# A change to a kernel

A Trainium2 kernel in raw Bass. Each change is traced through the code before it is run; then its result is given, and at the end why.

## The inputs

From the reference program:

~~~python
D_MODEL = 1024
BATCH = 1
SEQ = 256
DEPTH = 2
N_MIXERS = 4
EPS = 1e-6
Q_BLOCK = 128
CHUNK = 128
MLA_HEADS = 8
MLA_NOPE = 128
MLA_ROPE = 64
MLA_V = 128
MLA_Q_LORA = 384
MLA_KV_LORA = 256
ROPE_THETA = 10000.0
DIFF_HEADS = 8
DIFF_HD = D_MODEL // (2 * DIFF_HEADS)
MLSTM_HEADS = 8
MLSTM_QK = D_MODEL // 2 // MLSTM_HEADS
MLSTM_V = D_MODEL // MLSTM_HEADS
RET_HEADS = D_MODEL // 256
RET_QK = 256
RET_V = 2 * D_MODEL // RET_HEADS
FFN_HIDDEN = 2816
CONV_W = 3
DEPTH_2 = 1
ATT_HEADS = 8
ATT_HEAD_DIM = 128
ATT_WIDTH = ATT_HEADS * ATT_HEAD_DIM
MOBA_BLOCK = 256
MOBA_TOPK = 3
Q_CHUNK = 128
ROPE_THETA_2 = 500000.0
ROPE_DIM = ATT_HEAD_DIM // 4
GDN_HEADS = 8
GDN_KDIM = 128
GDN_VDIM = 128
GDN_KWIDTH = GDN_HEADS * GDN_KDIM
GDN_VWIDTH = GDN_HEADS * GDN_VDIM
CONV_WIDTH = 4
GDN_CHUNK = 64
NEG = -1e30
IN_COLS = int(sum(IN_SPLITS))
IN_OFFSETS = [int(o) for o in np.cumsum(IN_SPLITS)[:-1]]
_drawn_inputs = setup_inputs
def setup_inputs(seed=0):
    out = dict(first_inputs(seed))
    for name, value in second_inputs(seed + 1).items():
        if name != "x":
            out[name + "_2"] = value
    return out
def setup_inputs(seed=0):
    import zlib
    import numpy as np
    out = dict(_drawn_inputs(seed))
    spreads = {}
    factors = {'ffn_conv_b': 3.934, 'diff_subln_g': 4.383, 'gdn_norm_w_2': 3.041, 'post_norm_w_2': 2.798}
    for name, (base, spread) in spreads.items():
        noise = np.random.default_rng([zlib.crc32(name.encode()), seed]).standard_normal(out[name].shape)
        drawn = base * np.exp(spread * noise) if base else spread * noise
        out[name] = __import__('jax').numpy.asarray(drawn.astype(out[name].dtype))
    for name, factor in factors.items():
        out[name] = (out[name] * factor).astype(out[name].dtype)
    return out
~~~

## The kernel

This version passes the check below. Parts that the changes do not touch are left out, as marked.

~~~python
from contextlib import ExitStack
import math
import numpy as np
import concourse.bass as bass
from concourse import mybir
F32 = mybir.dt.float32
F32R = mybir.dt.float32r
ALU = mybir.AluOpType
ACT = mybir.ActivationFunctionType
AX = mybir.AxisListType
P = 128
TOK = 256
NT = TOK // P
D = 1024
KB = D // P
EPS = 1e-6
HEADS = 8
FFN = 2816
FFN_STEPS = FFN // (2 * P)
PAIRS = HEADS // 2
MLA_QL, MLA_KVL, MLA_ROPE, MLA_NOPE = 384, 256, 64, 128
MLA_QB, MLA_KVB = MLA_QL // P, MLA_KVL // P
MLA_SCALE = (MLA_NOPE + MLA_ROPE) ** -0.5
MLA_DOWN = MLA_QL + MLA_KVL + MLA_ROPE
DIFF_SCALE = 64 ** -0.5
LAM_INIT = 0.8 - 0.6 * math.exp(-0.3)
ATT_SCALE = P ** -0.5
# ... lines 28 to 30 left out
    def __init__(self, name, widths, count, gpsimd_low=(), lagging=()):
        self.name, self.widths, self.count, self.gpsimd_low, self.lagging = name, widths, count, gpsimd_low, lagging
        self.base = {}
def phases():
    every = {k: 1024 for k in range(6)}
    four = {k: 1024 for k in range(4)}
    ph = dict(
        down_a=Phase("down_a", {k: MLA_DOWN for k in range(6)}, 1),
        down_b=Phase("down_b", {k: MLA_DOWN for k in range(2)}, 1),
        mla=Phase("mla", {0: MLA_QB * 256, 1: MLA_KVB * 256, 2: 1024}, HEADS, lagging=(2,)),
        ffn0=Phase("ffn0", every, FFN_STEPS, (3,), (5,)),
        diff=Phase("diff", {k: 1024 for k in (2, 0, 1, 3)}, HEADS, (1, 3), (3,)),
        ffn1=Phase("ffn1", every, FFN_STEPS, (3,), (5,)),
# ... lines 44 to 49 left out
    used = dict.fromkeys(range(6), 0)
# ... lines 51 to 57 left out
    ph["att"].after, ph["out"].after = [ph["out"]], []
    return ph
# ... lines 60 to 67 stand in the diff
NVEC = sum(w for _, w in VEC.values())
FIRST_VEC = VEC["conv"][0]
# ... lines 70 to 72 left out
for _n, _w in (("ident", P), ("upper", P), ("strict_lower", P), ("level1", P), ("level1_t", P),
               ("levels", LEVELS * P), ("ones", P), ("causal", 3 * P), ("dist", NT * TOK),
               ("mla_cos", NT * MLA_ROPE), ("mla_sin", NT * MLA_ROPE), ("mla_rot", TOK),
               ("att_cos", NT * 2 * ROT), ("att_sin", NT * 2 * ROT)):
    _const(_n, _w)
NCONST = sum(w for _, w in CONST.values())
def constants():
    c = np.zeros((P, NCONST), np.float32)
    def put(name, a):
        o, w = CONST[name]
        c[:, o:o + w] = np.asarray(a, np.float32).reshape(P, w)
# ... lines 84 to 112 left out
def lay_out(a):
# ... lines 114 to 116 left out
    def put(name, x):
        o, w = VEC[name]
        v[:, o:o + w] = np.asarray(x).reshape(P, w)
# ... lines 120 to 127 stand in the diff
    put("gdn_gain", channels(f["gdn_norm_w_2"][0]))
    put("conv", f["conv_w_2"][0].reshape(4, 3, HEADS, P).transpose(3, 2, 1, 0))
    taps = np.concatenate([f["ffn_conv_w"], f["ffn_conv_b"][:, None]], 1)
    put("ffn_conv", taps.reshape(2, 4, 2, FFN_STEPS, 2, P).transpose(5, 0, 3, 4, 2, 1))
    slopes = 2.0 ** (-8.0 * np.arange(1, HEADS + 1) / HEADS)
    put("slope", np.broadcast_to(-slopes / DIFF_SCALE, (P, HEADS)))
    put("dt", np.broadcast_to(np.repeat(f["dt_bias_2"][0], 2), (P, 16)))
# ... lines 135 to 145 stand in the diff
    down = np.concatenate([f["mla_w_dq"][0], f["mla_w_dkv"][0]], 1).reshape(KB, P, MLA_DOWN)
    chunks("down_a", {k: down[k:k + 1] for k in range(6)})
    chunks("down_b", {k: down[6 + k:7 + k] for k in range(2)})
    def rows(w):
# ... lines 150 to 156 left out
    for layer in range(2):
        up = f["ffn_w_up"][layer].reshape(KB, P, 2, FFN_STEPS, 2, P)
# ... lines 159 to 178 left out
def build(nc, dram, y_out):
    ph = phases()
    ctx = ExitStack()
    scope = [ctx]
    def sb(name, shape, dt=F32):
        return scope[-1].enter_context(nc.sbuf_tensor(name, shape, dt))
# ... lines 185 to 188 left out
    def sem(name):
        return ctx.enter_context(nc.semaphore(name))
    def sems(prefix, names):
        return {n: sem(f"{prefix}_{n}") for n in names.split()}
    raw = [sb(f"raw{k}", [P, 1024]) for k in range(5)]
    high = [sb(f"high{k}", [P, 1024], F32R) for k in range(5)]
    low = [sb(f"low{k}", [P, 1024], F32R) for k in range(5)]
# ... lines 196 to 209 stand in the diff
    open_scope()
    raw.append(sb("raw5", [P, 1024]))
# ... lines 212 to 218 stand in the diff
    def vcol(name, at=0, width=None):
        o, w = VEC[name]
        if isinstance(at, int):
# ... lines 222 to 227 stand in the diff
        return ap.unsqueeze(1).to_broadcast([P, n, ap.shape[1]])
    landed = [sem(f"landed{k}") for k in range(6)]
    high_done = [sem(f"high_done{k}") for k in range(6)]
    low_done = [sem(f"low_done{k}") for k in range(6)]
    used = [sem(f"used{k}") for k in range(6)]
    def load(sp, p, k, i):
        n, w = p.base[k] + i, p.widths[k]
        src = dram[f"w_{p.name}_{k}"]
        if not (isinstance(n, int) and n == 0):
            sp.wait_ge(low_done[k], n)
        at = slice(i * P, (i + 1) * P) if isinstance(i, int) else bass.ds(i * P, P)
# ... lines 239 to 251 left out
    def refill(split, p, k, i):
        if not (isinstance(i, int) and i == p.count - 1):
            return split(p, k, i + 1)
        for q in p.after:
            if k in q.widths:
                return split(q, k, 0)
# ... lines 258 to 264 left out
    def lo_of(eng, is_gpsimd=False):
        return lambda p, k, i: split_low(eng, is_gpsimd, p, k, i)
    def chunk_ready(pe, p, k, i):
        pe.wait_ge(low_done[k], p.base[k] + i + 1)
    def mm3(pe, out, lhs, rhs, start, stop):
        pe.matmul(out, lhs[0], rhs[0], start=start, stop=False)
        pe.matmul(out, lhs[0], rhs[1], start=False, stop=False)
        return pe.matmul(out, lhs[1], rhs[0], start=False, stop=stop)
    def both(h, l, *at):
# ... lines 274 to 296 stand in the diff
        def __call__(self, ins):
            ins.then_inc(self.s, 1)
            self.k += 1
            assert self.k <= self.per
            self.eng.wait_ge(self.s, self.at + self.k)
    def over(eng, count, body, peel_end=1):
        body(0)
        with eng.Fori(1, count - peel_end) as i:
            body(eng.snap(i))
# ... lines 306 to 315 stand in the diff
                act.wait_ge(*turned(bank))
            if p >= banks:
                act.wait_ge(s["xl"], base + p - banks + 1)
            act.activation(h, src, ACT.Copy, scale=gain).then_inc(s["xh"], 1)
    def evac_split_dve(dve, items, base, s):
# ... lines 321 to 401 stand in the diff
    ckh, ckl = sb("ckh", [P, MLA_KVB, TOK], F32R), sb("ckl", [P, MLA_KVB, TOK], F32R)
    rope_pad = sb("rope_pad", [P, NT, P])
# ... lines 404 to 409 left out
    oh, ol = sb("oh", [P, TOK], F32R), sb("ol", [P, TOK], F32R)
    def down_pe(pe):
        for b in range(KB):
# ... lines 413 to 419 stand in the diff
                last = mm3(pe, acc[:, 2 + t, 0:320], x, wslot(k, MLA_QL, MLA_DOWN), b == 0, b == KB - 1)
            last.then_inc(used[k], 1)
        pe.wait_ge(m["cn"], 4)
        pe.wait_ge(m["rope_k"], 3)
        for src, bank, half in ((0, 0, 0), (1, 0, 1), (2, 1, 0), (3, 1, 1), (4, 2, 0), (5, 2, 1)):
# ... lines 425 to 427 left out
            if half:
                last.then_inc(m["turned"], 1)
    latent = sb("latent", [P, NT, 5 * P])
    def latent_items():
        def item(src, bank, half):
            h, l, gain = ((cqh, cql, vcol("q_gain", src, 1)) if src < 3 else (ckh, ckl, vcol("kv_gain", src - 3, 1)))
# ... lines 434 to 436 left out
    def down_act(act):
        split = hi_of(act)
# ... lines 439 to 443 left out
        for t in range(NT):
            act.activation(hn[:, t, MLA_QL:MLA_QL + MLA_KVL], acc[:, 2 + t, 0:MLA_KVL], ACT.Square,
                           accum_out=stat[:, 6 + t:7 + t]).then_inc(m["sq"], 1)
# ... lines 447 to 459 left out
    def down_dve(dve):
        split = lo_of(dve)
# ... lines 462 to 464 left out
        dve.tensor_tensor(mean[:, 4:8], stat[:, 4:8], vcol("norm_scale", 0, 4), ALU.mult).then_inc(m["mean"], 1)
        dve.wait_ge(m["mean"], 1)
        dve.tensor_scalar(mean[:, 4:8], mean[:, 4:8], EPS, None, ALU.add).then_inc(m["mean"], 1)
# ... lines 468 to 472 left out
        dve.tensor_tensor(rope_pad[:, :, MLA_ROPE:P], rope_a[:], rope_b[:], ALU.add).then_inc(m["rope_k"], 1)
        dve.wait_ge(m["root"], 1)
        for t in range(NT):
            dve.tensor_scalar(latent[:, t, 0:MLA_QL], acc[:, t, 0:MLA_QL], stat[:, 12 + t:13 + t], None, ALU.mult).then_inc(m["cn"], 1)
            dve.tensor_scalar(latent[:, t, MLA_QL:5 * P], acc[:, 2 + t, 0:MLA_KVL], stat[:, 14 + t:15 + t], None,
                              ALU.mult).then_inc(m["cn"], 1)
        for k in range(2):
            refill(split, ph["down_b"], k, 0)
        evac_split_dve(dve, latent_items(), 0, m)
        first_of_next(split, ph["down_b"])
    def down_pool(pool):
        pool.wait_ge(m["mean"], 2)
        pool.tensor_tensor(stat[:, 12:16], mean[:, 4:8], power[:, 0:4], ALU.pow).then_inc(m["root"], 1)
    def mla_pe(pe):
        def queries_keys(j):
            chunk_ready(pe, ph["mla"], 0, j)
            chunk_ready(pe, ph["mla"], 1, j)
            if isinstance(j, int) and j == 0:
                pe.wait_ge(m["xl"], 5)
# ... lines 492 to 495 left out
            project_t(pe, W[0][:, TOK:2 * TOK], 1, 256, 0, (ckh, ckl), MLA_KVB).then_inc(m["qk"], 1)
# ... lines 497 to 541 left out
        with pe.Fori(2, HEADS - 1) as r:
            head(pe.snap(r))
# ... lines 544 to 550 stand in the diff
            act.wait_ge(m["qk"], j + 1)
            act.activation(q_sb[:], W[0][:, 0:TOK], ACT.Copy)
            act.activation(k_sb[:], W[0][:, TOK:2 * TOK], ACT.Copy).then_inc(h["qkev"], 1)
        def head(i):
# ... lines 555 to 557 left out
            for t in range(NT):
                last = act.activation(prob[:, t, :], W[2][:, t * TOK:(t + 1) * TOK], ACT.Exp, bias=soft[:, 4 + t:5 + t],
                                      scale=MLA_SCALE, accum_out=soft[:, 8 + t:9 + t])
# ... lines 561 to 577 left out
        split = lo_of(dve)
# ... lines 579 to 605 left out
            dve.tensor_tensor(ol[:], W[3][:, 0:TOK], oh[:], ALU.subtract).then_inc(h["ol"], 1)
# ... lines 607 to 614 left out
    hh = [sb(f"hh{j}", [P, TOK], F32R) for j in range(2)]
    hl = [sb(f"hl{j}", [P, TOK], F32R) for j in range(2)]
    def ffn_pe(pe, layer):
        p = (ph["ffn0"], ph["ffn1"])[layer]
        done = layer * FFN_STEPS
        def up(j, i):
            for gate, bank in ((1, 2 * j), (0, 2 * j + 1)):
                chunk_ready(pe, p, bank, i)
                if not (isinstance(i, int) and i + done == 0):
                    pe.wait_ge(f[j]["g_tap"] if gate else f[j]["v_tap"], 2 * (i + done))
                first = isinstance(i, int) and i == 0 and j == 0 and gate
                project_t(pe, W[bank][:, 0:TOK], bank, arriving=2 * layer + 1 if first else None).then_inc(used[bank], 1)
        def down(j, i, start=False, stop=False):
            chunk_ready(pe, p, 4 + j, i)
            pe.wait_ge(f[j]["hl"], i + done + 1)
            rows_out(pe, 4 + j, hh[j], hl[j], start, stop).then_inc(used[4 + j], 1)
        def step(i):
            up(0, i)
            if not (isinstance(i, int) and i == 0):
# ... lines 634 to 641 stand in the diff
    def ffn_act(act, layer):
        p = (ph["ffn0"], ph["ffn1"])[layer]
        done = layer * FFN_STEPS
        split = hi_of(act)
        def block(j, i, between):
            late = j == 1 and isinstance(i, int) and i == FFN_STEPS - 1
            for value in range(2):
                bank, s = 2 * j + value, f[j]
                act.wait_ge(used[bank], p.base[bank] + i + 1)
                if value and not (isinstance(i, int) and i + done == 0):
                    act.wait_ge(s["h32"], i + done)
                act.activation((cg, cv)[value][j][:], W[bank][:, 0:TOK], ACT.Identity,
                               scale=ffn_taps(layer, i, j, value, 1, 0),
                               bias=ffn_taps(layer, i, j, value, 3, 0)).then_inc((s["g_mid"], s["v_mid"])[value], 1)
                if not late:
                    refill(split, p, bank, i)
            act.wait_ge(f[j]["g_tap"], 2 * (i + done) + 2)
            act.activation(gelu[j][:], cg[j][:], ACT.Gelu_apprx_tanh).then_inc(f[j]["gelu"], 1)
            act.wait_ge(f[j]["h32"], i + done + 1)
            if not (isinstance(i, int) and i + done == 0):
                act.wait_ge(used[4 + j], used_before(i, j))
            act.activation(hh[j][:], h32[j][:], ACT.Copy).then_inc(f[j]["hh"], 1)
            if late:
                for bank in (2 * j, 2 * j + 1):
                    refill(split, p, bank, i)
            between()
        def used_before(i, j):
            return p.base[4 + j] + i
# ... lines 670 to 677 stand in the diff
        p = (ph["ffn0"], ph["ffn1"])[layer]
        done = layer * FFN_STEPS
        split = lo_of(dve)
        def block(j, i):
            last_step = isinstance(i, int) and i == FFN_STEPS - 1
            for value in range(2):
                bank, s = 2 * j + value, f[j]
                mid, tap, c = (s["g_mid"], s["v_mid"])[value], (s["g_tap"], s["v_tap"])[value], (cg, cv)[value][j]
                dve.wait_ge(mid, i + done + 1)
                dve.scalar_tensor_tensor(c[:, 1:TOK], W[bank][:, 0:TOK - 1], ffn_taps(layer, i, j, value, 0, 0),
                                         c[:, 1:TOK], ALU.mult, ALU.add).then_inc(tap, 1)
                dve.wait_ge(tap, 2 * (i + done) + 1)
                dve.scalar_tensor_tensor(c[:, 0:TOK - 1], W[bank][:, 1:TOK], ffn_taps(layer, i, j, value, 2, 0),
                                         c[:, 0:TOK - 1], ALU.mult, ALU.add).then_inc(tap, 1)
                if not (j and last_step):
                    refill(split, p, bank, i)
# ... lines 694 to 703 stand in the diff
            refill(split, p, 4, i)
        over(dve, FFN_STEPS, step)
        refill(split, p, 5, FFN_STEPS - 1)
    def ffn_pool(pool, layer):
        p = (ph["ffn0"], ph["ffn1"])[layer]
        done = layer * FFN_STEPS
        split = lo_of(pool, True)
        def hidden(j, i):
            s = f[j]
            pool.wait_ge(s["gelu"], i + done + 1)
            pool.wait_ge(s["v_tap"], 2 * (i + done) + 2)
# ... lines 715 to 718 left out
            pool.tensor_tensor(hl[j][:], h32[j][:], hh[j][:], ALU.subtract).then_inc(s["hl"], 1)
        def step(i):
            hidden(0, i)
            if not (isinstance(i, int) and i == 0):
                refill(split, p, 5, i - 1)
            refill(split, p, 0, i)
            refill(split, p, 1, i)
            hidden(1, i)
            refill(split, p, 2, i)
            refill(split, p, 3, i)
            refill(split, p, 4, i)
            if isinstance(i, int) and i == FFN_STEPS - 1:
                first_of_next(split, p)
# ... lines 732 to 743 left out
        dve.tensor_scalar(sub[:], vcol("sub_gain"), 1.0 - LAM_INIT, None, ALU.mult)
# ... lines 745 to 755 left out
    def diff_pe(pe):
# ... lines 757 to 760 left out
        def values(j):
# ... lines 762 to 764 left out
            project_t(pe, W[1][:, 0:TOK], 2).then_inc(used[2], 1)
# ... lines 766 to 770 left out
        def turn_result(i):
            pe.wait_ge(d["on"], i + 1)
            for t in range(NT):
                last = pe.transpose(W[3][:, t * P:(t + 1) * P], onorm[:, t, :], ident)
            last.then_inc(d["ot"], 1)
# ... lines 776 to 783 stand in the diff
            pe.wait_ge(h["qkev"], i + 1 + DIFF_SEEN)
# ... lines 785 to 827 left out
        split = hi_of(act)
# ... lines 829 to 876 left out
        split = lo_of(dve)
# ... lines 878 to 894 left out
            dve.scalar_tensor_tensor(ol[:], W[3][:, 0:TOK], sub[:], oh[:], ALU.mult, ALU.subtract).then_inc(h["ol"], 1)
# ... lines 896 to 942 left out
        split = lo_of(pool, True)
        def result_root(i):
            pool.wait_ge(d["ms"], i + 1)
            pool.tensor_tensor(stat[:, 12:14], mean[:, 4:6], power[:, 0:2], ALU.pow).then_inc(d["root"], 1)
# ... lines 947 to 964 left out
    z_ = sems("z", "pe act dve")
# ... lines 966 to 969 left out
    gdn_gain = sb("gdn_gain", [P, 1])
    obh, obl = sb("obh", [P, HEADS, TOK], F32R), sb("obl", [P, HEADS, TOK], F32R)
# ... lines 972 to 978 stand in the diff
                last = mm3(pe, W[0][:, t * 16:(t + 1) * 16], (xh[:, b, t * P:(t + 1) * P], xl[:, b, t * P:(t + 1) * P]),
                           wslot(4, b * 16, (b + 1) * 16), b == 0, b == KB - 1)
        last.then_inc(used[4], 1)
# ... lines 982 to 988 left out
    def gates_act(act):
        act.wait_ge(z_["dve"], 1)
        act.activation(gate["th"][:], W[0][:, 0:32].rearrange("p (t x) -> p x t", t=NT)[:, 0:8, :], ACT.Tanh,
                       scale=0.5).then_inc(z_["act"], 1)
# ... lines 993 to 1014 left out
        dve.scalar_tensor_tensor(gate["sp"][:], gate["z"][:], 0.0, gate["ln"][:], ALU.max, ALU.add).then_inc(z_["dve"], 1)
# ... lines 1016 to 1020 left out
        dve.tensor_scalar(gdn_gain[:], vcol("gdn_gain"), 0.5, None, ALU.mult).then_inc(z_["dve"], 1)
# ... lines 1022 to 1030 left out
    e_ = sems("e", "turned turned_v sums cums tv grown sq mean root tk back backev dd exp lu be kk mk mt mtev init_g bm init_v "
              "xm tt x t f1 f1ev f2 f2ev f3 f3ev f4 osq oss om oroot on ot o32 oh ol chain")
    tanh_ = [sb(f"tanh{x}", [P, TOK]) for x in range(4)]
    open_scope()
    conv = [sb(f"conv{x}", [P, TOK]) for x in range(3)]
# ... lines 1036 to 1039 left out
    mean8, root8, fac8 = sb("mean8", [P, 8]), sb("root8", [P, 8]), sb("fac8", [P, 8])
    sq = sb("sq", [P, 8, P])
# ... lines 1042 to 1177 left out
    def gate_at(name, j, step=1, chunk=None):
# ... lines 1179 to 1188 left out
        dve.tensor_scalar(mean8[:], ssq[:], 0.25, EPS, ALU.mult, ALU.add).then_inc(e_["mean"], 1)
# ... lines 1190 to 1221 left out
    def init_dve(dve, j):
        dve.wait_ge(e_["mtev"], j + 1)
        chain = Chain(dve, e_["init_v"], 2, j)
        chain(dve.tensor_tensor(bm[:, 1, :, :], mt[:], repeat(cst("level1_t"), 4), ALU.mult))
# ... lines 1226 to 1232 stand in the diff
            pool.wait_ge(e_["mk"], j)
        for e in range(2):
            pool.tensor_tensor(mask_e[:, e, 1, :, :], dec_u[:, 2 * e:2 * e + 2, :], repeat(cst("upper"), NT), ALU.mult)
        last = pool.tensor_tensor(dec_l[:], dec_l[:], repeat(cst("strict_lower"), 4), ALU.mult)
# ... lines 1237 to 1370 left out
        split = hi_of(act)
# ... lines 1372 to 1402 left out
        split = hi_of(act)
# ... lines 1404 to 1436 left out
        dve.tensor_tensor(ogn[:], quad(A[1]), spread(root4[:], P), ALU.mult).then_inc(e_["on"], 1)
# ... lines 1438 to 1462 left out
        split = lo_of(pool, True)
# ... lines 1464 to 1481 left out
        pool.tensor_tensor(obl[:, pair, :], og32[:], obh[:, pair, :], ALU.subtract).then_inc(e_["ol"], 1)
    def gdn_pool(pool):
        split = lo_of(pool, True)
# ... lines 1485 to 1574 left out
        split = hi_of(act)
# ... lines 1576 to 1625 left out
        split = lo_of(dve)
# ... lines 1627 to 1681 left out
    def att_pool(pool):
        split = lo_of(pool, True)
        def head(i):
# ... lines 1685 to 1691 left out
            at = slice(i, i + 1) if isinstance(i, int) else bass.ds(i, 1)
# ... lines 1693 to 1705 left out
    mgh, mgl = sb("mgh", [P, TOK], F32R), sb("mgl", [P, TOK], F32R)
    def out_pe(pe):
# ... lines 1708 to 1714 stand in the diff
                chunk_ready(pe, ph["out"], k, i)
                if not is0(i):
                    pe.wait_ge(freed[0], i + freed[1])
                project_t(pe, W[k][:, 0:TOK], k, x=x).then_inc(used[k], 1)
                if k == 1 and not is0(i):
                    add_output(i - 1, start=isinstance(i, int) and i == 1)
        pe.wait_ge(h["ol"], HEADS + ATT_SEEN)
        pe.wait_ge(t_["zs"], HEADS)
        pe.wait_ge(e_["ol"], PAIRS)
# ... lines 1724 to 1729 left out
        split = hi_of(act)
# ... lines 1731 to 1747 left out
        split = lo_of(dve)
# ... lines 1749 to 1766 left out
    def out_pool(pool):
        split = lo_of(pool, True)
        def group(i):
            refill(split, ph["out"], 0, i)
            refill(split, ph["out"], 1, i)
            if not is0(i):
                refill(split, ph["out"], 4, i - 1)
# ... lines 1774 to 1781 stand in the diff
        start_sp(sp)
# ... lines 1783 to 1792 left out
        def load_loop(p):
# ... lines 1794 to 1804 left out
            with sp.Fori(2, p.count) as r:
                i = sp.snap(r)
                order = [*prompt, *p.lagging] if late else [*prompt[:2], *p.lagging, *prompt[2:]]
# ... lines 1808 to 1829 left out
        for p in ph.values():
            if p.name == "gdn":
                load_pairs(p, ph["gdnz"])
# ... lines 1833 to 1841 stand in the diff
        pre_pe(pe, 0)
# ... lines 1843 to 1857 left out
    def _(act):
# ... lines 1859 to 1861 left out
        act.wait_ge(g["tables"], 32)
        pre_act_split(act, 0)
        for k in range(2, 6):
# ... lines 1865 to 1890 stand in the diff
        out_act(act)
# ... lines 1892 to 1928 stand in the diff
        out_dve(dve)
        post_dve(dve, 4, ph["out"], 4)
# ... lines 1931 to 1957 stand in the diff
    import concourse.bacc as bacc
# ... lines 1959 to 1961 left out
    dram = {n[3:]: nc.dram_tensor(n, a.shape, F32, kind="ExternalInput").ap() for n, a in arrays.items()}
# ... lines 1963 to 1966 left out
~~~

## The check

Each version is built for the chip and then run in the instruction-level simulator with its race detector on. The run must end, and the outputs must be finite and agree with the reference within bounds. A version can fail by a data race, a semaphore race, a deadlock, NaN or inf, wrong values, a read of memory that it has not written, or a refusal by the build. The simulator fills memory that was never written with NaN and refuses most reads of bytes that still belong to an earlier tile. The race detector takes semaphore waits and drains, with what follows from them, as order. Queue order serves between TensorE's matmuls and transposes, except in the row-tile case below; on another engine it does not order a compute instruction's write after an earlier compute instruction's read, whatever the distance. It also counts as data races, when nothing orders them, two engines on one PSUM bank and 32-partition quadrant, reads included; two matmuls from different row tiles of one tiling mode into one bank and quadrant; and two Pool instructions in which different Q7 cores both read or both write the same 16 partitions, the cores being counted from each operand's start partition. A wait on an engine's compute instruction covers its earlier compute instructions. Most reads of SBUF or PSUM bytes last written under another tensor's name are refused, padding included.

## Change 1, to the kernel above

~~~diff
--- before.py
+++ after.py
@@ -60,8 +60,8 @@
 VEC = {}
 def _vec(name, width):
     VEC[name] = (sum(w for _, w in VEC.values()), width)
-for _n, _w in (("pre_gain", 5 * KB), ("q_gain", MLA_QB), ("kv_gain", MLA_KVB), ("sub_gain", 1),
-               ("gdn_gain", 1), ("norm_scale", 8), ("conv", HEADS * 12), ("ffn_conv", 2 * FFN_STEPS * 16),
+for _n, _w in (("q_gain", MLA_QB), ("kv_gain", MLA_KVB), ("sub_gain", 1),
+               ("gdn_gain", 1), ("norm_scale", 8), ("power", 8), ("conv", HEADS * 12), ("ffn_conv", 2 * FFN_STEPS * 16),
                ("slope", HEADS), ("dt", 2 * HEADS), ("a_log", 2 * HEADS), ("lam", 256),
                ("l2_factor", 8)):
     _vec(_n, _w)
@@ -120,8 +120,6 @@
     def channels(x):
         return x.reshape(-1, P).T
     ng = f["norm_g"]
-    put("pre_gain", np.concatenate([channels(g) for g in (ng[0, 0], ng[0, 2], ng[1, 0], ng[1, 2],
-                                                          f["pre_norm_w_2"][0])], 1))
     put("q_gain", channels(f["mla_q_norm_g"][0]))
     put("kv_gain", channels(f["mla_kv_norm_g"][0]))
     put("sub_gain", channels(f["diff_subln_g"][0]))
@@ -135,11 +133,14 @@
     put("a_log", np.broadcast_to(np.repeat(f["a_log_2"][0], 2), (P, 16)))
     put("lam", np.broadcast_to(f["diff_lambda"][0].reshape(-1), (P, 256)))
     put("norm_scale", np.broadcast_to(np.array([1 / MLA_QL, 1 / MLA_QL, 1 / MLA_KVL, 1 / MLA_KVL, 0, 0, 0, 0]), (P, 8)))
+    put("power", np.full((P, 8), -0.5))
     fac = np.array([0.5 * P ** -0.5, 0.5 * P ** -0.5, 0.5, 0.5] * 2)
     put("l2_factor", np.broadcast_to(fac, (P, 8)))
     out["vec"] = v
-    out["post_gain"] = np.ascontiguousarray(np.broadcast_to(
-        np.stack([ng[0, 1], ng[0, 3], ng[1, 1], ng[1, 3], f["post_norm_w_2"][0]])[:, None], (5, P, D)))
+    post = np.stack([ng[0, 1], ng[0, 3], ng[1, 1], ng[1, 3], f["post_norm_w_2"][0]])
+    pre = np.stack([ng[0, 0], ng[0, 2], ng[1, 0], ng[1, 2], f["pre_norm_w_2"][0]])
+    out["post_gain"] = np.ascontiguousarray(np.broadcast_to(post[:, None], (5, P, D)))
+    out["pre_gain"] = np.ascontiguousarray(np.broadcast_to(pre[:, None], (5, P, D)))
     def chunks(name, parts):
         for slot, x in parts.items():
             out[f"w_{name}_{slot}"] = np.ascontiguousarray(x).reshape(x.shape[0] * P, -1)
@@ -196,14 +197,14 @@
     const = sb("const", [P, NCONST])
     vec = sb("vec", [P, NVEC])
     post_gain = sb("post_gain_sb", [P, D])
+    pre_gain = sb("pre_gain_sb", [P, D])
     hid = sb("hid", [P, NT, D])
     hn = sb("hn", [P, NT, D])
     junk = sb("junk", [P, 512])
     xh = sb("xh", [P, KB, TOK], F32R)
     xl = sb("xl", [P, KB, TOK], F32R)
-    stat = sb("stat", [P, 16])
+    stat = sb("stat", [P, 24])
     mean = sb("mean", [P, 16])
-    power = sb("power", [P, 8])
     v_sb = sb("v_sb", [P, NT, P])
     soft = sb("soft", [P, 16])
     o32 = sb("o32", [P, TOK])
@@ -212,7 +213,8 @@
     high.append(sb("high5", [P, 1024], F32R))
     low.append(sb("low5", [P, 1024], F32R))
     acc = ctx.enter_context(nc.psum_tensor("acc", [P, 4, 512], F32))
-    W = [ctx.enter_context(nc.psum_tensor(f"work{k}", [P, 512], F32)) for k in range(4)]
+    work = ctx.enter_context(nc.psum_tensor("work", [P, 4, 512], F32))
+    W = [work[:, k, :] for k in range(4)]
     def cst(name, shape=None, **dims):
         o, w = CONST[name]
         return const[:, o:o + w] if shape is None else const[:, o:o + w].rearrange(shape, **dims)
@@ -222,6 +224,7 @@
             return vec[:, o + at:o + at + (width or w)]
         return vec[:, bass.ds(at + o, width)]
     ident = cst("ident")
+    power = vcol("power")
     def spread(ap, n):
         return ap.unsqueeze(2).to_broadcast([P, ap.shape[1], n])
     def repeat(ap, n):
@@ -274,23 +277,27 @@
         return h[at], l[at]
     def wslot(k, a, b):
         return high[k][:, a:b], low[k][:, a:b]
-    SPLIT_ORDER = [0, 2, 4, 6, 1, 3, 5, 7]
     def project_t(pe, out, k, width=P, offset=0, x=None, blocks=KB, arriving=None):
         x = x or (xh, xl)
-        order = range(blocks) if arriving is None else SPLIT_ORDER
-        for n, b in enumerate(order):
-            if arriving is not None:
-                pe.wait_ge(n_["xl"], KB * arriving + max(n + 1, 5))
+        for b in range(blocks):
+            if arriving is not None and b % 4 == 0:
+                pe.wait_ge(n_["xl"], 4 * arriving + 2 + b // 2)
             o = b * width + offset
-            last = mm3(pe, out, wslot(k, o, o + P), (x[0][:, b, :], x[1][:, b, :]), n == 0, n == blocks - 1)
+            last = mm3(pe, out, wslot(k, o, o + P), (x[0][:, b, :], x[1][:, b, :]), b == 0, b == blocks - 1)
+        return last
+    def rows_of_tile(pe, t, k, oh, ol, start, stop):
+        for half in range(2):
+            c = half * 512
+            last = mm3(pe, acc[:, 2 * t + half, :], (oh[:, t * P:(t + 1) * P], ol[:, t * P:(t + 1) * P]),
+                       wslot(k, c, c + 512), start, stop)
         return last
     def rows_out(pe, k, oh, ol, start, stop):
         for t in range(NT):
-            for half in range(2):
-                c = half * 512
-                last = mm3(pe, acc[:, 2 * t + half, :], (oh[:, t * P:(t + 1) * P], ol[:, t * P:(t + 1) * P]),
-                           wslot(k, c, c + 512), start, stop)
+            last = rows_of_tile(pe, t, k, oh, ol, start, stop)
         return last
+    def rows_out_end(pe, k, oh, ol):
+        rows_of_tile(pe, 0, k, oh, ol, False, True).then_inc(q_["acc"], 1)
+        rows_of_tile(pe, 1, k, oh, ol, False, True).then_inc(used[k], 1)
     class Chain:
         def __init__(self, eng, s, per, i, seen=0):
             self.eng, self.s, self.per, self.at, self.k = eng, s, per, i * per + seen, 0
@@ -306,10 +313,10 @@
         for i in range(count - peel_end, count):
             body(i)
     g = sems("g", "x tables const")
-    n_ = sems("n", "hid sq mean root hn turned xh xl")
+    n_ = sems("n", "hid sq mean root hn turned xh xl gain")
     h = sems("h", "qkev s mx sm e p pt ptev vev pv oh ol rope roped turned turned_ev")
     DIFF_SEEN, ATT_SEEN = HEADS, 2 * HEADS
-    q_ = sems("q", "sq mean root upd gain")
+    q_ = sems("q", "acc sq mean root upd gain")
     def evac_split_act(act, items, banks, base, s, turned=None):
         for p, (src, gain, h, l, bank) in enumerate(items):
             if turned:
@@ -321,81 +328,137 @@
         for p, (src, gain, h, l, bank) in enumerate(items):
             dve.wait_ge(s["xh"], base + p + 1)
             dve.scalar_tensor_tensor(l, src, gain, h, ALU.mult, ALU.subtract).then_inc(s["xl"], 1)
-    def x_items(n):
-        out = []
-        for p in range(KB):
-            b = SPLIT_ORDER[p]
-            out.append((W[b // 2][:, (b % 2) * TOK:(b % 2 + 1) * TOK], vcol("pre_gain", n * KB + b, 1),
-                        xh[:, b, :], xl[:, b, :], b // 2))
-        return out
+    def turned(t, half):
+        return work[:, 2 * t + half, :].rearrange("p (b k) -> p b k", k=P)
+    def x_part(x, t, half):
+        return x[:, 4 * half:4 * half + 4, t * P:(t + 1) * P]
     def pre_pe(pe, n):
         for t in range(NT):
-            pe.wait_ge(n_["hn"], 2 * n + t + 1)
-            for b in range(KB):
-                last = pe.transpose(W[b // 2][:, (b % 2) * TOK + t * P:(b % 2) * TOK + (t + 1) * P],
-                                    hn[:, t, b * P:(b + 1) * P], ident)
-                if b % 2 and t == NT - 1:
-                    last.then_inc(n_["turned"], 1)
+            for half in range(2):
+                pe.wait_ge(n_["hn"], 4 * n + 2 * t + half + 1)
+                for b in range(4):
+                    at = (4 * half + b) * P
+                    last = pe.transpose(work[:, 2 * t + half, b * P:(b + 1) * P], hn[:, t, at:at + P], ident)
+                last.then_inc(n_["turned"], 1)
+    def cols(half):
+        return slice(512 * half, 512 * half + 512)
+    def pre_square(act, n, t):
+        for half in range(2):
+            if n:
+                act.wait_ge(n_["hid"], 4 * (n - 1) + 2 * t + half + 1)
+            elif half == 0:
+                act.wait_ge(g["x"], 16 * (t + 1))
+            c = cols(half)
+            act.activation(hn[:, t, c], hid[:, t, c], ACT.Square, scale=1 / 32,
+                           accum_out=stat[:, 16 + 2 * t + half:17 + 2 * t + half]).then_inc(n_["sq"], 1)
+    def pre_split_act(act, n, t):
+        for half in range(2):
+            act.wait_ge(n_["turned"], 4 * n + 2 * t + half + 1)
+            act.activation(x_part(xh, t, half), turned(t, half), ACT.Copy).then_inc(n_["xh"], 1)
+    def pre_mean(dve, n, t):
+        dve.wait_ge(n_["sq"], 4 * n + 2 * t + 2)
+        dve.tensor_scalar(mean[:, t:t + 1], stat[:, 16 + 2 * t:17 + 2 * t], stat[:, 17 + 2 * t:18 + 2 * t], EPS,
+                          ALU.add, ALU.add).then_inc(n_["mean"], 1)
+    def pre_norm(dve, n, t, half):
+        dve.wait_ge(n_["root"], 2 * n + t + 1)
+        if t == 0 and half == 0:
+            dve.wait_ge(n_["gain"], 16 * (n + 1))
+        c = cols(half)
+        dve.scalar_tensor_tensor(hn[:, t, c], hid[:, t, c], stat[:, 8 + t:9 + t], pre_gain[:, c], ALU.mult,
+                                 ALU.mult).then_inc(n_["hn"], 1)
+    def pre_split_dve(dve, n):
+        for half in range(2):
+            for t in range(NT):
+                dve.wait_ge(n_["xh"], 4 * n + 2 * t + half + 1)
+                dve.tensor_tensor(x_part(xl, t, half), turned(t, half), x_part(xh, t, half),
+                                  ALU.subtract).then_inc(n_["xl"], 1)
+    def pre_pool(pool, n, t):
+        pool.wait_ge(n_["mean"], 2 * n + t + 1)
+        pool.tensor_tensor(stat[:, 8 + t:9 + t], mean[:, t:t + 1], power[:, 0:1], ALU.pow).then_inc(n_["root"], 1)
+    def acc_ready(eng, n, t, p, k):
+        if t == 0:
+            eng.wait_ge(q_["acc"], n + 1)
+        else:
+            eng.wait_ge(used[k], p.base[k] + p.count)
+    def post_square(act, n, t, p, k):
+        acc_ready(act, n, t, p, k)
+        for half in (0, 1):
+            if half == 1:
+                act.wait_ge(q_["upd"], 4 * n + 2 * t + 1)
+            act.activation(junk[:], acc[:, 2 * t + half, :], ACT.Square, scale=1 / 32,
+                           accum_out=stat[:, 20 + 2 * t + half:21 + 2 * t + half]).then_inc(q_["sq"], 1)
+    def post_gained(dve, n, t, p, k):
+        acc_ready(dve, n, t, p, k)
+        if t == 0:
+            dve.wait_ge(q_["gain"], 16 * (n + 1))
+        for half in (1, 0):
+            if half == 0:
+                dve.wait_ge(q_["sq"], 4 * n + 2 * t + 1)
+            dve.tensor_tensor(hn[:, t, cols(half)], acc[:, 2 * t + half, :], post_gain[:, cols(half)],
+                              ALU.mult).then_inc(q_["upd"], 1)
+    def post_mean(dve, n, t):
+        dve.wait_ge(q_["sq"], 4 * n + 2 * t + 2)
+        dve.tensor_scalar(mean[:, 2 + t:3 + t], stat[:, 20 + 2 * t:21 + 2 * t], stat[:, 21 + 2 * t:22 + 2 * t], EPS,
+                          ALU.add, ALU.add).then_inc(q_["mean"], 1)
+    def post_add(dve, n, t):
+        dve.wait_ge(q_["upd"], 4 * n + 2 * t + 2)
+        dve.wait_ge(q_["root"], 2 * n + t + 1)
+        for half in range(2):
+            c = cols(half)
+            dve.scalar_tensor_tensor(hid[:, t, c], hn[:, t, c], stat[:, 10 + t:11 + t], hid[:, t, c], ALU.mult,
+                                     ALU.add).then_inc(n_["hid"], 1)
+    def post_pool(pool, n, t):
+        pool.wait_ge(q_["mean"], 2 * n + t + 1)
+        pool.tensor_tensor(stat[:, 10 + t:11 + t], mean[:, 2 + t:3 + t], power[:, 0:1], ALU.pow).then_inc(q_["root"], 1)
+    def post_act(act, n, p, k):
+        for t in range(NT):
+            post_square(act, n, t, p, k)
+    def post_dve(dve, n, p, k):
+        for t in range(NT):
+            post_gained(dve, n, t, p, k)
+            post_mean(dve, n, t)
+            post_add(dve, n, t)
     def pre_act(act, n):
         for t in range(NT):
-            if n:
-                act.wait_ge(n_["hid"], 2 * (n - 1) + t + 1)
-            elif t == 0:
-                act.wait_ge(g["x"], 16)
-            act.activation(hn[:, t, :], hid[:, t, :], ACT.Square, accum_out=stat[:, t:t + 1]).then_inc(n_["sq"], 1)
+            pre_square(act, n, t)
     def pre_act_split(act, n):
-        evac_split_act(act, x_items(n), 4, KB * n, n_, lambda bank: (n_["turned"], 4 * n + bank + 1))
+        for t in range(NT):
+            pre_split_act(act, n, t)
     def pre_dve(dve, n):
+        pre_mean(dve, n, 0)
+        pre_norm(dve, n, 0, 0)
+        pre_mean(dve, n, 1)
+        pre_norm(dve, n, 0, 1)
+        for half in range(2):
+            pre_norm(dve, n, 1, half)
+    def boundary_act(act, n, p, k):
+        post_act(act, n, p, k)
+        pre_act(act, n + 1)
+        pre_act_split(act, n + 1)
+    def boundary_dve(dve, n, p, k):
+        post_dve(dve, n, p, k)
+        pre_dve(dve, n + 1)
+        pre_split_dve(dve, n + 1)
+    def boundary_pool(pool, n):
         for t in range(NT):
-            dve.wait_ge(n_["sq"], 2 * n + t + 1)
-            dve.tensor_scalar(mean[:, t:t + 1], stat[:, t:t + 1], 1.0 / D, EPS, ALU.mult, ALU.add).then_inc(n_["mean"], 1)
-            dve.wait_ge(n_["root"], 2 * n + t + 1)
-            dve.tensor_scalar(hn[:, t, :], hid[:, t, :], stat[:, 8 + t:9 + t], None, ALU.mult).then_inc(n_["hn"], 1)
-    def pre_dve_split(dve, n):
-        evac_split_dve(dve, x_items(n), KB * n, n_)
-    def pre_pool(pool, n):
+            post_pool(pool, n, t)
         for t in range(NT):
-            pool.wait_ge(n_["mean"], 2 * n + t + 1)
-            pool.tensor_tensor(stat[:, 8 + t:9 + t], mean[:, t:t + 1], power[:, 0:1], ALU.pow).then_inc(n_["root"], 1)
-    def post_act(act, n, p, k):
-        act.wait_ge(used[k], p.base[k] + p.count)
+            pre_pool(pool, n + 1, t)
+        pool.wait_ge(q_["upd"], 4 * n + 4)
+        pool.dma_start(post_gain[:], dram["post_gain"][n + 1]).then_inc(q_["gain"], 16)
+        if n < 3:
+            pool.wait_ge(n_["hn"], 4 * n + 8)
+            pool.dma_start(pre_gain[:], dram["pre_gain"][n + 2]).then_inc(n_["gain"], 16)
+    def start_sp(sp):
         for t in range(NT):
-            if t:
-                act.wait_ge(q_["upd"], 2 * n + 1)
-            act.activation(xh[:, 4 * t:4 * t + 4, :].rearrange("p b k -> p (b k)"),
-                           acc[:, 2 * t:2 * t + 2, :].rearrange("p a b -> p (a b)"), ACT.Square,
-                           accum_out=stat[:, 2 + t:3 + t]).then_inc(q_["sq"], 1)
-    def post_dve(dve, n, p, k):
-        dve.wait_ge(q_["gain"], 16 * (n + 1))
-        dve.wait_ge(used[k], p.base[k] + p.count)
-        for t in (1, 0):
-            if t == 0:
-                dve.wait_ge(q_["sq"], 2 * n + 1)
-                dve.tensor_scalar(mean[:, 2:3], stat[:, 2:3], 1.0 / D, EPS, ALU.mult, ALU.add).then_inc(q_["mean"], 1)
-            dve.tensor_tensor(hn[:, t, :], acc[:, 2 * t:2 * t + 2, :].rearrange("p a b -> p (a b)"), post_gain[:],
-                              ALU.mult).then_inc(q_["upd"], 1)
-        dve.wait_ge(q_["sq"], 2 * n + 2)
-        dve.tensor_scalar(mean[:, 3:4], stat[:, 3:4], 1.0 / D, EPS, ALU.mult, ALU.add).then_inc(q_["mean"], 1)
-        dve.wait_ge(q_["upd"], 2 * n + 2)
-        for t in range(NT):
-            dve.wait_ge(q_["root"], 2 * n + t + 1)
-            dve.scalar_tensor_tensor(hid[:, t, :], hn[:, t, :], stat[:, 10 + t:11 + t], hid[:, t, :], ALU.mult,
-                                     ALU.add).then_inc(n_["hid"], 1)
-    def post_pool(pool, n):
-        for t in range(NT):
-            pool.wait_ge(q_["mean"], 2 * n + t + 1)
-            pool.tensor_tensor(stat[:, 10 + t:11 + t], mean[:, 2 + t:3 + t], power[:, 0:1], ALU.pow).then_inc(q_["root"], 1)
-        if n < 4:
-            pool.wait_ge(q_["upd"], 2 * n + 2)
-            pool.dma_start(post_gain[:], dram["post_gain"][n + 1]).then_inc(q_["gain"], 16)
-    def start_sp(sp):
-        sp.dma_start(hid[:], dram["x"].rearrange("(t p) d -> p t d", p=P)).then_inc(g["x"], 16)
+            sp.dma_start(hid[:, t, :], dram["x"][t * P:(t + 1) * P, :]).then_inc(g["x"], 16)
         sp.dma_start(const[:, 0:P], dram["const"][:, 0:P]).then_inc(g["tables"], 16)
         sp.dma_start(vec[:, 0:FIRST_VEC], dram["vec"][:, 0:FIRST_VEC]).then_inc(g["tables"], 16)
     def start_later_sp(sp):
         sp.dma_start(const[:, P:NCONST], dram["const"][:, P:NCONST]).then_inc(g["const"], 16)
         sp.dma_start(vec[:, FIRST_VEC:NVEC], dram["vec"][:, FIRST_VEC:NVEC]).then_inc(g["const"], 16)
     def start_pool(pool):
+        pool.dma_start(pre_gain[:], dram["pre_gain"][0]).then_inc(n_["gain"], 16)
         pool.dma_start(post_gain[:], dram["post_gain"][0]).then_inc(q_["gain"], 16)
     m = sems("m", "sq mean root cn turned xh xl krev rope_k qk")
     cqh, cql = sb("cqh", [P, MLA_QB, TOK], F32R), sb("cql", [P, MLA_QB, TOK], F32R)
@@ -413,7 +476,7 @@
             p, k = (ph["down_a"], b) if b < 6 else (ph["down_b"], b - 6)
             chunk_ready(pe, p, k, 0)
             if b == 0:
-                pe.wait_ge(n_["xl"], KB)
+                pe.wait_ge(n_["xl"], 4)
             for t in range(NT):
                 x = (xh[:, b, t * P:(t + 1) * P], xl[:, b, t * P:(t + 1) * P])
                 mm3(pe, acc[:, t, 0:MLA_QL], x, wslot(k, 0, MLA_QL), b == 0, b == KB - 1)
@@ -544,7 +607,7 @@
         head(HEADS - 1)
         chunk_ready(pe, ph["mla"], 2, HEADS - 1)
         pe.wait_ge(h["ol"], HEADS)
-        rows_out(pe, 2, oh, ol, False, True).then_inc(used[2], 1)
+        rows_out_end(pe, 2, oh, ol)
     def mla_act(act):
         split = hi_of(act)
         def take_qk(j):
@@ -634,8 +697,23 @@
                 down(1, i - 1)
             up(1, i)
             down(0, i, start=isinstance(i, int) and i == 0)
-        over(pe, FFN_STEPS, step)
-        down(1, FFN_STEPS - 1, stop=True)
+        step(0)
+        with pe.Fori(1, FFN_STEPS - 1) as r:
+            step(pe.snap(r))
+        last = FFN_STEPS - 1
+        up(0, last)
+        up(1, last)
+        down(1, last - 1)
+        for t in range(NT):
+            for j in range(2):
+                if t == 0:
+                    chunk_ready(pe, p, 4 + j, last)
+                    pe.wait_ge(f[j]["hl"], last + done + 1)
+                rows = rows_of_tile(pe, t, 4 + j, hh[j], hl[j], False, j == 1)
+                if t == 0 and j == 1:
+                    rows.then_inc(q_["acc"], 1)
+                if t == 1:
+                    rows.then_inc(used[4 + j], 1)
     def ffn_taps(layer, i, j, value, tap, lo_, hi_=None):
         at = layer * FFN_STEPS * 16 + (2 * j + value) * 4 + tap
         return vcol("ffn_conv", i * 16 + at, 1)
@@ -670,8 +748,11 @@
         def step(i):
             if isinstance(i, int) and i == FFN_STEPS - 1:
                 first_of_next(split, p)
-            block(0, i, lambda: None if isinstance(i, int) and i == 0 else refill(split, p, 5, i - 1))
-            block(1, i, lambda: refill(split, p, 4, i))
+            end = isinstance(i, int) and i == FFN_STEPS - 1
+            block(0, i, lambda: None if end or isinstance(i, int) and i == 0 else refill(split, p, 5, i - 1))
+            block(1, i, lambda: refill(split, p, 5, i - 1) if end else refill(split, p, 4, i))
+            if end:
+                refill(split, p, 4, i)
         over(act, FFN_STEPS, step)
         refill(split, p, 5, FFN_STEPS - 1)
     def ffn_dve(dve, layer):
@@ -694,10 +775,11 @@
         def step(i):
             last_step = isinstance(i, int) and i == FFN_STEPS - 1
             block(0, i)
-            if not (isinstance(i, int) and i == 0):
+            if not last_step and not (isinstance(i, int) and i == 0):
                 refill(split, p, 5, i - 1)
             block(1, i)
             if last_step:
+                refill(split, p, 5, i - 1)
                 for bank in (2, 3):
                     refill(split, p, bank, i)
                 first_of_next(split, p)
@@ -776,8 +858,10 @@
         def add_output(i):
             chunk_ready(pe, ph["diff"], 3, i)
             pe.wait_ge(h["ol"], i + 1 + DIFF_SEEN)
-            int_ = isinstance(i, int)
-            rows_out(pe, 3, oh, ol, int_ and i == 0, int_ and i == HEADS - 1).then_inc(used[3], 1)
+            if isinstance(i, int) and i == HEADS - 1:
+                rows_out_end(pe, 3, oh, ol)
+            else:
+                rows_out(pe, 3, oh, ol, isinstance(i, int) and i == 0, False).then_inc(used[3], 1)
         def head(i):
             first = isinstance(i, int) and i == 0
             more = not (isinstance(i, int) and i == HEADS - 1)
@@ -972,7 +1056,7 @@
     def flat(t):
         return t[:].rearrange("p h t -> p (h t)")
     def gates_pe(pe):
-        pe.wait_ge(n_["xl"], KB * 5)
+        pe.wait_ge(n_["xl"], 4 * 5)
         chunk_ready(pe, ph["gates"], 4, 0)
         for t in range(NT):
             for b in range(KB):
@@ -1226,7 +1310,7 @@
         chain(dve.tensor_tensor(inv[:, 1, :, :], repeat(ident, 4), bm[:, 1, :, :], ALU.subtract))
     def root_pool(pool, j):
         pool.wait_ge(e_["mean"], j + 1)
-        pool.tensor_tensor(root8[:], mean8[:], power[:], ALU.pow).then_inc(e_["root"], 1)
+        pool.tensor_tensor(root8[:], mean8[:], power, ALU.pow).then_inc(e_["root"], 1)
     def mask_pool(pool, j):
         pool.wait_ge(e_["exp"], j + 1)
         if not is0(j):
@@ -1708,7 +1792,10 @@
         def add_output(i, start=False, stop=False):
             chunk_ready(pe, ph["out"], 4, i)
             pe.wait_ge(r_["ml"], i + 1 + DVE_SEEN)
-            rows_out(pe, 4, mgh, mgl, start, stop).then_inc(used[4], 1)
+            if stop:
+                rows_out_end(pe, 4, mgh, mgl)
+            else:
+                rows_out(pe, 4, mgh, mgl, start, stop).then_inc(used[4], 1)
         def group(i):
             for k, x, freed in ((0, (xh, xl), (r_["tha"], ACT_SEEN)), (1, (xh, xl), (r_["thb"], ACT_SEEN)),
                                 (2, (oah, oal), (r_["ma"], DVE_SEEN)), (3, (obh, obl), (r_["mb"], DVE_SEEN))):
@@ -1774,8 +1861,6 @@
             refill(split, ph["out"], 2, i)
             refill(split, ph["out"], 3, i)
         over(pool, HEADS, group)
-    stored = sem("stored")
-    ready = sems("s", "power")
     block = ctx.enter_context(nc.Block())
     @block.sync
     def _(sp):
@@ -1833,9 +1918,10 @@
             elif p.name != "gdnz":
                 load_loop(p)
         for t in range(NT):
-            sp.wait_ge(n_["hid"], 8 + t + 1)
-            sp.dma_start(y_out[t * P:(t + 1) * P, :], hid[:, t, :]).then_inc(stored, 16)
-        sp.wait_ge(stored, 16 * NT)
+            for half in range(2):
+                sp.wait_ge(n_["hid"], 16 + 2 * t + half + 1)
+                sp.dma_start(y_out[t * P:(t + 1) * P, cols(half)], hid[:, t, cols(half)]).then_inc(g["x"], 16)
+        sp.wait_ge(g["x"], 16 * NT + 16 * NT * 2)
     @block.tensor
     def _(pe):
         pe.wait_ge(g["tables"], 32)
@@ -1865,26 +1951,18 @@
             split_high(act, ph["down_a"], k, 0)
         down_act(act)
         mla_act(act)
-        post_act(act, 0, ph["mla"], 2)
-        pre_act(act, 1)
-        pre_act_split(act, 1)
+        boundary_act(act, 0, ph["mla"], 2)
         first_of_next(hi_of(act), ph["mla"])
         refill(hi_of(act), ph["mla"], 2, HEADS - 1)
         act.wait_ge(g["const"], 32)
         ffn_act(act, 0)
-        post_act(act, 1, ph["ffn0"], 5)
-        pre_act(act, 2)
-        pre_act_split(act, 2)
+        boundary_act(act, 1, ph["ffn0"], 5)
         diff_setup_act(act)
         diff_act(act)
-        post_act(act, 2, ph["diff"], 3)
-        pre_act(act, 3)
-        pre_act_split(act, 3)
+        boundary_act(act, 2, ph["diff"], 3)
         refill(hi_of(act), ph["diff"], 3, HEADS - 1)
         ffn_act(act, 1)
-        post_act(act, 3, ph["ffn1"], 5)
-        pre_act(act, 4)
-        pre_act_split(act, 4)
+        boundary_act(act, 3, ph["ffn1"], 5)
         gates_act(act)
         gdn_act(act)
         att_act(act)
@@ -1892,37 +1970,28 @@
         post_act(act, 4, ph["out"], 4)
     @block.vector
     def _(dve):
-        dve.memset(power[:], -0.5).then_inc(ready["power"], 1)
-        dve.wait_ge(g["x"], 16)
+        dve.wait_ge(g["x"], 32)
         pre_dve(dve, 0)
         for k in range(2):
             split_low(dve, False, ph["down_a"], k, 0)
         dve.wait_ge(g["tables"], 32)
-        pre_dve_split(dve, 0)
+        pre_split_dve(dve, 0)
         for k in range(2, 6):
             split_low(dve, False, ph["down_a"], k, 0)
         dve.wait_ge(g["const"], 32)
         down_dve(dve)
         mla_dve(dve)
-        post_dve(dve, 0, ph["mla"], 2)
-        pre_dve(dve, 1)
-        pre_dve_split(dve, 1)
+        boundary_dve(dve, 0, ph["mla"], 2)
         first_of_next(lo_of(dve), ph["mla"])
         refill(lo_of(dve), ph["mla"], 2, HEADS - 1)
         ffn_dve(dve, 0)
-        post_dve(dve, 1, ph["ffn0"], 5)
-        pre_dve(dve, 2)
-        pre_dve_split(dve, 2)
+        boundary_dve(dve, 1, ph["ffn0"], 5)
         diff_setup_dve(dve)
         diff_dve(dve)
-        post_dve(dve, 2, ph["diff"], 3)
-        pre_dve(dve, 3)
-        pre_dve_split(dve, 3)
+        boundary_dve(dve, 2, ph["diff"], 3)
         refill(lo_of(dve), ph["diff"], 3, HEADS - 1)
         ffn_dve(dve, 1)
-        post_dve(dve, 3, ph["ffn1"], 5)
-        pre_dve(dve, 4)
-        pre_dve_split(dve, 4)
+        boundary_dve(dve, 3, ph["ffn1"], 5)
         gates_dve(dve)
         gdn_dve(dve)
         att_dve(dve)
@@ -1931,27 +2000,25 @@
     @block.gpsimd
     def _(pool):
         start_pool(pool)
-        pool.wait_ge(ready["power"], 1)
-        pre_pool(pool, 0)
+        pool.wait_ge(g["tables"], 32)
+        for t in range(NT):
+            pre_pool(pool, 0, t)
         down_pool(pool)
-        post_pool(pool, 0)
-        pre_pool(pool, 1)
+        boundary_pool(pool, 0)
         first_of_next(lo_of(pool, True), ph["mla"])
         ffn_pool(pool, 0)
-        post_pool(pool, 1)
-        pre_pool(pool, 2)
+        boundary_pool(pool, 1)
         diff_pool(pool)
-        post_pool(pool, 2)
-        pre_pool(pool, 3)
+        boundary_pool(pool, 2)
         refill(lo_of(pool, True), ph["diff"], 3, HEADS - 1)
         ffn_pool(pool, 1)
-        post_pool(pool, 3)
-        pre_pool(pool, 4)
+        boundary_pool(pool, 3)
         pool.wait_ge(g["const"], 32)
         gdn_pool(pool)
         att_pool(pool)
         out_pool(pool)
-        post_pool(pool, 4)
+        for t in range(NT):
+            post_pool(pool, 4, t)
     close_scope()
     ctx.close()
 def kernel(**inputs):
~~~

### Trace

1. Hunks in order.
- VEC loses "pre_gain" and gains "power" ahead of "conv". `lay_out` makes a DRAM array pre_gain (5, P, D).
- SBUF gains `pre_gain_sb`, `stat` widens to 24 and the `power` tile goes. PSUM `work` is one tensor of four banks.
- `project_t` waits on n_["xl"] in two steps. `rows_of_tile` and `rows_out_end` add q_["acc"].
- The norm helpers are rewritten in halves, with n_["gain"], q_["acc"], counts of 4 per n, and the `boundary_*` helpers.
- x is loaded by two DMAs on g["x"]. `start_pool` loads pre_gain[0].
- Down, mla, ffn, diff, gates and out move to the new counts, and the FFN end is reordered by tile.
- Stores go by half and count on g["x"]. The engine blocks call the boundary helpers.

2. Does `power` have a writer before its first read? The widths before power are 3+2+1+1+8, so power is columns 15 to 22 and FIRST_VEC = 23. The DMA `vec[:, 0:FIRST_VEC]` covers it. Pool runs `pool.wait_ge(g["tables"], 32)` before `pre_pool`, and two table DMAs give exactly 32. The operand is SBUF, which Pool may read.

3. What does splitting the x load do? Both hid DMAs are issued with no wait between them, each `.then_inc(g["x"], 16)`. ACT runs `act.wait_ge(g["x"], 16 * (t + 1))`: 16 for t=0, 32 for t=1. "DMA: Bandwidth & Descriptors" in the Trainium skill says two DMAs in flight on one semaphore can fill an intermediate count from each other, so 16 does not prove that tile 0 landed. DVE waits for 32 and is sound. The wait at 16 is a real suspicion of a semaphore race. How the checker orders increments from a single SP queue is not printed, so it stays open.

4. First norm, n=0. ACT squares give sq 1..4. `pre_mean(0)` waits sq 2 and `pre_mean(1)` waits 4. Pool roots need mean 1 and 2. `pre_norm(0, 0, 0)` waits root 1 and n_["gain"] >= 16, and `start_pool` supplies that 16. Norms raise hn to 4. Could the norm of a half overwrite hn while ACT squares write it? The wait for sq 2 precedes the tile 0 norms, and sq 4 precedes tile 1. These are ordered.

5. Transposes for n=0 wait hn 1..4 and write work banks 0..3 in turn, raising turned to 1..4. ACT waits turned 1..4 and writes xh. DVE takes half 0 of t=0 and 1 (xh 1 and 3), then half 1 (xh 2 and 4). So xl is 4 at the end, and `pe.wait_ge(n_["xl"], 4)` fits. With arriving=1, project_t waits 4+2+0=6 at b=0 and 8 at b=4. After 6, half 0 of both tiles is done, which matches blocks 0..3.

6. Second norm, n=1, through `boundary_dve(0)`. `post_dve(0)` comes first. q_["acc"] is raised to 1 by `rows_out_end`, and used[2] marks tile 1. q_["gain"] >= 16 comes from start_pool. For t=0, DVE takes bank 1 while ACT takes bank 0. ACT then waits upd 1 for bank 1, and DVE waits sq 1 for bank 0. For t=1 the waits are upd 3 and sq 3. The banks cross without collision. The means reach 1 and 2, the roots come from Pool, and hid rises to 4.

7. `pre_dve(1)` then starts. ACT waits hid 1..4, so sq becomes 5..8. `pre_mean(1, 0)` waits 6, raising mean to 3. Pool's `pre_pool(1, 0)` raises root to 3. `pre_norm(dve, 1, 0, 0)` waits root 3, which is met, and then `dve.wait_ge(n_["gain"], 16 * (n + 1))`, which is 32.

8. Who raises n_["gain"] to 32? Increments are listed from the diff, since the name is new and unchanged left-out lines cannot contain it. `start_pool` loads `dram["pre_gain"][0]`, giving 16. `boundary_pool(0)` loads `dram["pre_gain"][n + 2]`, that is row 2. Calls with n=1 and n=2 load rows 3 and 4. No line loads row 1. `down_pool` is printed whole and holds one wait and one pow. The new gpsimd block issues no gain DMA between it and `boundary_pool(0)`.

9. Can the row 2 load at least release the wait, giving wrong values instead? It is preceded by `pool.wait_ge(n_["hn"], 4 * n + 8)`, which is 8 for n=0. hn stands at 4 after the first norm. The only hn increments are in `pre_norm`, and the next is behind DVE's wait for 32. Pool's load stands behind hn 8 and DVE waits for gain 32: a closed circle. Other engines cannot break it. PE sits in `pre_pe(1)` or later on hn 5, and ACT waits on turned 5.

10. Is Pool reached at that point? `pool.wait_ge(q_["upd"], 4 * n + 4)` is 4, met by post_gained. But `pre_pool(1, 1)` stands ahead of it and of the post_gain DMA, and Pool stops there at mean 4, which `pre_mean(1, 1)` raises only behind DVE's wait for gain 32. The stop does not depend on the schedule.

11. Remaining places. In the FFN end, used[4] is raised once and used[5] once, q_["acc"] is raised at t=0 j=1, and the start was set at i=0, so the counts agree. ACT delays refill 5 to follow block 1, matching DVE. xl of 4*5=20 for gates fits five norms. The final g["x"] wait is 32+64=96, and four half stores of 16 supply 64. post_gain is loaded for n=0..3 through `boundary_pool`, rows 1..4, so the q_["gain"] waits up to 80 are met. The contrast with pre_gain, which gets four loads for five norms, confirms the missing one.

12. Weighing. Two suspicions remain. The wait at g["x"] 16 is met earlier in time, and a detector may call it a semaphore race. It is possible rather than certain, since that depends on the treatment of same-queue DMAs. The absent load of row 1 is certain on every schedule: DVE needs 32, Pool gives the second 16 only after hn 8, and hn stays at 4. The forecast is a hang at the first boundary, with the semaphore race as second choice.

Verdict before the run: it deadlocks (chance of passing: 2 in 100).

### Result

The version failed with a semaphore race.

~~~text
SemaphoreRace: Activation (I-4234) waits for semaphore $124 g_x >= 16, which can be met by SP (I-52) (incremented it to 16) and also by SP (I-53) (incremented it to 32): on hardware the wait may pass after either.
~~~

## Trying a fix

Step 3: SP's two loads of x, I-52 and I-53, both raise `g["x"]`, and ACT's I-4234 waits for 16. I-53's increment must follow I-52's; an SP wait supplies that without another semaphore. Steps 8 and 9 name the absent row 1 load of pre_gain, mended too.

~~~diff
--- before.py
+++ after.py
@@ -452,4 +452,6 @@
     def start_sp(sp):
         for t in range(NT):
+            if t:
+                sp.wait_ge(g["x"], 16 * t)
             sp.dma_start(hid[:, t, :], dram["x"][t * P:(t + 1) * P, :]).then_inc(g["x"], 16)
         sp.dma_start(const[:, 0:P], dram["const"][:, 0:P]).then_inc(g["tables"], 16)
@@ -2004,4 +2006,6 @@
         for t in range(NT):
             pre_pool(pool, 0, t)
+        pool.wait_ge(n_["hn"], 4)
+        pool.dma_start(pre_gain[:], dram["pre_gain"][1]).then_inc(n_["gain"], 16)
         down_pool(pool)
         boundary_pool(pool, 0)
~~~

Tile 1's increment now follows the 16 that ACT counts, and tile 0 is still squared on its own landing. Row 1 is loaded after hn 4, when all first norms have read row 0, so gain reaches 32 and later rows follow to 80. Neither new wait closes a circle: the first norm needs from Pool only the roots and the row 0 load, all issued before Pool's new wait. The main risk is a later fault, hidden until now, in the FFN end or the reuse of `junk`. Chance of passing: 77 in 100.

The patched version failed with a data race.

~~~text
RaceCondition: Single-core race (core 0)
WRITE(junk) without proper synchronization with prior op WRITE(junk) which is Activation instruction #101, but this WRITE is only synchronized with Activation instructions through #100.
Prior Instruction I-4390 : ACT Activation wait:S[q_acc]>=1 out=[dt.float32@junk_set:[[512, 128], [1, 512]], dt.float32@stat_set+20:[[24, 128], [1, 1]]] in=[dt.float32@acc_set:[[2048, 128], [1, 512]], 0, 0.03125, 0] func=ActivationFunctionType.Square  update:S[q_sq]++1
Current Instruction I-4392 : ACT Activation wait:S[q_upd]>=1 out=[dt.float32@junk_set:[[512, 128], [1, 512]], dt.float32@stat_set+21:[[24, 128], [1, 1]]] in=[dt.float32@acc_set+512:[[2048, 128], [1, 512]], 0, 0.03125, 0] func=ActivationFunctionType.Square  update:S[q_sq]++1
~~~

### A second try, on top of the first

The race on `g["x"]` is gone and the run reaches the first `post_square`; a fault that it hid now shows. I-4390 squares bank 0 of acc after q_acc 1 and fills all 512 columns of `junk`. I-4392, ACT instruction 102 at the latest reading of the message's own count, squares bank 1 after q_upd 1 and fills the same columns. That upd comes from DVE's product on bank 1, which waited for q_acc, not for ACT's q_sq, so I-4392 is synchronized only through #100 and I-4390 is #101. The change moved this dump from separate parts of `xh` to one `junk`. The same slip stands between half 1 of t=0 and half 0 of t=1, where the only wait is on `used[k]`. The repair tried here has ACT wait for its own previous square at both places; `junk` holds only one half, so disjoint columns are not available in it.

~~~diff
--- before.py
+++ after.py
@@ -386,4 +386,6 @@
             if half == 1:
                 act.wait_ge(q_["upd"], 4 * n + 2 * t + 1)
+            if t or half:
+                act.wait_ge(q_["sq"], 4 * n + 2 * t + half)
             act.activation(junk[:], acc[:, 2 * t + half, :], ACT.Square, scale=1 / 32,
                            accum_out=stat[:, 20 + 2 * t + half:21 + 2 * t + half]).then_inc(q_["sq"], 1)
~~~

Before each square, q_sq has been raised 4n + 2t + half times by ACT alone, so the waits are 1, 2 and 3 at the first boundary, always reachable and not met by later increments. Between boundaries the chain from sq through mean, root and hid already orders `junk`. Two waits now precede half 1, which the build should accept. A fault in the reordered FFN end or a left-out line may remain, not having been reached yet. Chance of passing: 77 in 100.

The patched version passed the check.

The pass confirms the patched version: the row 1 load brings `n_["gain"]` to its next count, though no run tested that hunk alone; it was not run on a chip. The patch cures both races. It gives up the overlap of the two x loads: tile 1 and the table DMAs are issued after tile 0 lands. The second try's "ACT instruction 102" is not in the message, which of the two writes numbers only the prior one, #101.

## Why change 1 failed

A wait below the full total is a race when increments ordered neither after it nor after those it counts can fill it. The Trainium skill's DMA page gives the reason: for these loads of 128 partitions the 16 is sixteen engine completions, and stale partitions were observed on trn2. One load of all of `hid` protected the lines before. For the dump, the check gives ACT's queue no order between two writes; separate parts of `xh` kept them apart.

The trace in hindsight. Step 3 found the exact wait and the skill page's reason, then left it open because "How the checker orders increments from a single SP queue is not printed". Step 12 ranked it as "possible rather than certain" and put the hang first. Two printed texts close the question: the check takes semaphore waits and drains, with what follows from them, as order, and the DMA page gives the writes of two DMAs through one engine or queue no order. ACT meets this wait at its first square, long before the first boundary.

The hang of steps 7 to 10 is real by the printed counts but was never run: the race on x stopped the failing version and the race on `junk` stopped the first try, both before the second norm. The patched version has Pool wait for hn 4 and load row 1 ahead of `down_pool`.

No step weighed the new `junk` target. Step 6 followed the squares only for the banks they read and declared them free of collision. Listing what each square writes as well would have shown both halves filling one buffer with no wait between them on ACT's own earlier square.

To carry over. When one load is split into several DMAs on a shared semaphore with no wait between them, check every wait below the full total: it is a race unless the increments that it does not count are ordered after it or after those that it counts, and it ranks ahead of a later hang. When several instructions of one engine other than TensorE share a dump buffer, look for an order by waits or drains, direct or through other engines, between each write and the next, even if nothing reads the buffer.
